# A change to a kernel

A Trainium2 kernel in raw Bass. Each change is traced through the code before it is run; then its result is given, and at the end why.

## The inputs

From the reference program:

~~~python
D_MODEL = 1024
BATCH = 1
SEQ = 512
DEPTH = 1
DEC_BATCH = 1
DEC_SEQ = 1024
PAST_LEN = 128
H_RET = 8
DK_RET = 64
DV_RET = 64
RET_CHUNK = 128
H_MLA = 4
MLA_Q_RANK = 256
MLA_KV_RANK = 128
MLA_NOPE = 128
MLA_ROPE = 64
MLA_V = 128
Q_BLOCK = 128
ROPE_BASE = 10000.0
D_MIX = H_RET * DV_RET + H_MLA * MLA_V
D_IN = 2 * H_RET * DK_RET + 2 * H_RET * DV_RET + MLA_Q_RANK + MLA_KV_RANK + MLA_ROPE
N_GROUPS = 4
EXPERTS_PER_GROUP = 8
N_EXPERTS = N_GROUPS * EXPERTS_PER_GROUP
TOP_K = 2
D_EXPERT = 512
MOE_BLOCK = 128
EPS = 1e-6
kernel_name = 'hymba_retnet_mla_hmoe_encoder'
_drawn_inputs = setup_inputs
def setup_inputs(seed: int = 0) -> dict:
    key = jax.random.key(seed)
    ks = jax.random.split(key, 20)
    f32 = jnp.float32
    nrm = lambda k, shape, scale: jax.random.normal(k, shape, f32) * scale
    base_decay = -(5.0 + jnp.arange(H_RET, dtype=f32)) * math.log(2.0)
    return {
        'x_prompt': nrm(ks[0], (BATCH, SEQ, D_MODEL), 1.0),
        'x_sample': nrm(ks[1], (DEC_BATCH, DEC_SEQ, D_MODEL), 1.0),
        'g_mix': 1.0 + nrm(ks[2], (DEPTH, D_MODEL), 0.01),
        'w_in': nrm(ks[3], (DEPTH, D_MODEL, D_IN), D_MODEL ** -0.5),
        'ret_log_decay': base_decay[None, None, :] + nrm(ks[4], (DEPTH, 2, H_RET), 0.1),
        'ret_gn_g': 1.0 + nrm(ks[5], (DEPTH, H_RET * DV_RET), 0.01),
        'mla_q_norm_g': 1.0 + nrm(ks[6], (DEPTH, MLA_Q_RANK), 0.01),
        'w_q_up': nrm(ks[7], (DEPTH, MLA_Q_RANK, H_MLA * (MLA_NOPE + MLA_ROPE)), MLA_Q_RANK ** -0.5),
        'mla_kv_norm_g': 1.0 + nrm(ks[8], (DEPTH, MLA_KV_RANK), 0.01),
        'w_kv_up': nrm(ks[9], (DEPTH, MLA_KV_RANK, H_MLA * (MLA_NOPE + MLA_V)), MLA_KV_RANK ** -0.5),
        'w_out': nrm(ks[10], (DEPTH, D_MIX, D_MODEL), D_MIX ** -0.5),
        'g_ffn': 1.0 + nrm(ks[11], (DEPTH, D_MODEL), 0.01),
        'w_router_group': nrm(ks[12], (DEPTH, D_MODEL, N_GROUPS), D_MODEL ** -0.5),
        'w_router_expert': nrm(ks[13], (DEPTH, D_MODEL, N_EXPERTS), D_MODEL ** -0.5),
        'w_exp_gate': nrm(ks[14], (DEPTH, N_EXPERTS, D_MODEL, D_EXPERT), D_MODEL ** -0.5),
        'w_exp_up': nrm(ks[15], (DEPTH, N_EXPERTS, D_MODEL, D_EXPERT), D_MODEL ** -0.5),
        'w_exp_down': nrm(ks[16], (DEPTH, N_EXPERTS, D_EXPERT, D_MODEL), D_EXPERT ** -0.5),
        'g_final': 1.0 + nrm(ks[17], (D_MODEL,), 0.01),
    }
def setup_inputs(seed=0):
    import zlib
    import numpy as np
    out = dict(_drawn_inputs(seed))
    spreads = {}
    factors = {'g_mix': 3.03,
     'ret_gn_g': 5.763,
     'mla_q_norm_g': 8.0,
     'mla_kv_norm_g': 7.256,
     'g_ffn': 3.097,
     'g_final': 5.744}
    for name, (base, spread) in spreads.items():
        noise = np.random.default_rng([zlib.crc32(name.encode()), seed]).standard_normal(out[name].shape)
        drawn = base * np.exp(spread * noise) if base else spread * noise
        out[name] = __import__('jax').numpy.asarray(drawn.astype(out[name].dtype))
    for name, factor in factors.items():
        out[name] = (out[name] * factor).astype(out[name].dtype)
    return out
~~~

## The kernel

This version passes the check below. Parts that the changes do not touch are left out, as marked.

~~~python
from contextlib import ExitStack
import numpy as np
import concourse.bass as bass
from concourse import mybir
F32 = mybir.dt.float32
F32R = mybir.dt.float32r
BF16 = mybir.dt.bfloat16
I32 = mybir.dt.int32
U32 = mybir.dt.uint32
ALU = mybir.AluOpType
ACT = mybir.ActivationFunctionType
AX = mybir.AxisListType
P = 128
D = 1024
KD = D // P
SEQS = ((0, 4), (4, 8))
TILES = 12
TOK = TILES * P
HR, DR = 8, 64
RW = HR * DR
HM, NOPE, ROPE, VD = 4, 128, 64, 128
# ... lines 22 to 28 left out
class Steps:
    def __init__(self, eng, sem, per):
        self.eng, self.sem, self.per, self.base, self.n = eng, sem, per, 0, 0
    def begin(self, i):
        self.base, self.n = i * self.per, 0
    def end(self):
        assert self.n == self.per, (self.n, self.per)
    def done(self, ins):
        ins.then_inc(self.sem, 1)
        self.n += 1
    def settle(self):
        self.eng.wait_ge(self.sem, self.base + self.n)
    def chain(self, ins):
        self.done(ins)
        self.settle()
def pairs(eng, tiles, body):
    for half in (0, 1):
        body(0, half, False)
    with eng.Fori(1, tiles // 2 - 1) as r:
        for half in (0, 1):
            body(r, half, False)
    for half in (0, 1):
        body(tiles // 2 - 1, half, half == 1)
def settle_waits(eng, tick):
    eng.sem_inc(tick, 1)
def three_passes(pe, out, st_hi, st_lo, mv_hi, mv_lo, first, last):
    pe.matmul(out, st_hi, mv_hi, start=first, stop=False)
    pe.matmul(out, st_hi, mv_lo, start=False, stop=False)
    return pe.matmul(out, st_lo, mv_hi, start=False, stop=last)
def phase_sems(nc, ctx):
    sems = []
    def clear():
        nc.clear_and_free_semaphores(sems)
        nc.all_engine_barrier()
    ctx.callback(clear)
    return sems
def phase_sem(nc, sems, name):
    sems.append(nc.alloc_semaphore(name))
    return sems[-1]
def phase_project(nc, x_all, w_in, g_mix, g_q, g_kv, rope, ident_d, log_decay, gn_g, dist_d, index_d, span_d, mid, mixT, w_cat, absorb, shared):
    with ExitStack() as ctx:
        def sb(name, shape, dt=F32):
            return ctx.enter_context(nc.sbuf_tensor("a_" + name, shape, dt))
        sems = phase_sems(nc, ctx)
        def sem(name):
            return phase_sem(nc, sems, "a_" + name)
# ... lines 75 to 97 left out
        index, rate, wk = sb("index", [P, 4]), sb("rate", [P, 2, HR]), sb("wk", [P, 2, HR])
# ... lines 99 to 115 left out
        bank = [ctx.enter_context(nc.psum_tensor(f"a_p{i}", [P, 512], F32)) for i in range(8)]
# ... lines 117 to 138 left out
        s_ps, s_sc, s_o, s_osq, s_var, s_ort, s_rs, s_nrm = (
# ... lines 140 to 149 left out
        for first, tiles in SEQS:
# ... lines 151 to 159 left out
        block = ctx.enter_context(nc.Block())
        @block.sync
        def _(sp):
# ... lines 163 to 177 left out
            def load_kv(t):
# ... lines 179 to 181 left out
                else:
                    sp.wait_ge(s_o, t - 1)
# ... lines 184 to 197 left out
            sp.dma_start(index[:], index_d).then_inc(s_tabs, 16)
# ... lines 199 to 213 left out
            for t in range(N):
                if t == 4:
                    sp.wait_ge(s_o, 3)
# ... lines 217 to 257 left out
        def _(pe):
# ... lines 259 to 307 left out
            def outputs(t):
# ... lines 309 to 321 left out
                ins.then_inc(s_o, 1)
# ... lines 323 to 412 left out
        def _(act):
# ... lines 414 to 498 left out
            def square_out(t):
                act.wait_ge(s_o, t + 1)
# ... lines 501 to 572 left out
        def _(dve):
# ... lines 574 to 588 left out
            def center(t):
# ... lines 590 to 593 left out
                nc.vector.tensor_reduce(vm[:], v3, AX.X, ALU.add).then_inc(s_vm, 1)
                dve.wait_ge(s_vm, t + 1)
                nc.vector.scalar_tensor_tensor(out=v3, in0=vm[:].unsqueeze(2).broadcast_to([P, HR, DR]),
                                               scalar=-1.0 / DR, in1=v3, op0=ALU.mult, op1=ALU.add).then_inc(s_vc, 1)
# ... lines 598 to 632 left out
            def scan(t, part):
# ... lines 634 to 636 left out
                for i in due:
# ... lines 638 to 640 left out
                    if t == N - 1:
                        dve.wait_ge(s_qrot, part + 1)
# ... lines 643 to 650 left out
                    nc.vector.tensor_tensor(st[b][rows], st[b][rows], tmp, ALU.add).then_inc(s_scan, 1)
            def key_weights():
                dve.wait_ge(s_exps, 1)
                nc.vector.tensor_scalar(wk[:], wk[:], float(DR) ** -0.5, None, ALU.mult).then_inc(s_wk, 1)
            def decays():
                for h in range(HR):
# ... lines 657 to 660 left out
                    nc.vector.scalar_tensor_tensor(out=dmat[:, h % 2, h // 2, :], in0=dist[:, 1],
                                                   scalar=rate[:, 1, h:h + 1], in1=dtmp, op0=ALU.mult,
                                                   op1=ALU.add).then_inc(s_lin, 1)
                dve.wait_ge(s_dm, HR)
                nc.vector.tensor_scalar(dmat[:], dmat[:], float(DR) ** -0.5, None, ALU.mult).then_inc(s_wk, 1)
# ... lines 666 to 675 left out
            def decayed(t, odd):
                dve.wait_ge(s_ps, 2 * t + odd + 1)
                dve.wait_ge(s_wk, 2)
                if t:
                    dve.wait_ge(s_o, t)
# ... lines 681 to 684 left out
            def weigh_queries(t, r):
                dve.wait_ge(s_qd, 2 * t + r + 1)
                if t:
                    dve.wait_ge(s_o, t)
# ... lines 689 to 692 left out
            def latent(t):
# ... lines 694 to 715 left out
                nc.vector.tensor_tensor(both, kr1[:].unsqueeze(1).broadcast_to([P, 2, DR]),
                                        kr2[:].unsqueeze(1).broadcast_to([P, 2, DR]), ALU.add).then_inc(s_ctok, 1)
            def spread(t):
# ... lines 719 to 721 left out
                nc.vector.tensor_reduce(var[:], o_sb.rearrange("p (h d) -> p h d", h=HR), AX.X,
                                        ALU.add).then_inc(s_var, 1)
# ... lines 724 to 745 left out
            for first, tiles in SEQS:
                nc.vector.memset(st[first][0:DR], 0.0)
                nc.vector.memset(st[first + tiles - 1][DR:P], 0.0).then_inc(s_zero, 1)
# ... lines 749 to 795 left out
def out_piece(shared, table, k, c):
    first = table[k][c] * 512
    return shared[:, first:first + 512]
def phase_latent(nc, mid, w_cat, w_out, rope, ident_d, mixT, absorb, shared):
    SCALE = float(NOPE + ROPE) ** -0.5
    with ExitStack() as ctx:
        def sb(name, shape, dt=F32):
            return ctx.enter_context(nc.sbuf_tensor("c_" + name, shape, dt))
        sems = phase_sems(nc, ctx)
        def sem(name):
            return phase_sem(nc, sems, "c_" + name)
# ... lines 807 to 813 left out
        v_hi, v_lo = sb("v_hi", [P, TILES, P], F32R), sb("v_lo", [P, TILES, P], F32R)
# ... lines 815 to 817 left out
        pT3_hi, pT3_lo = sb("pT_hi", [P, 8, 512], F32R), sb("pT_lo", [P, 8, 512], F32R)
# ... lines 819 to 829 left out
        pt = ctx.enter_context(nc.psum_tensor("c_pt", [P, 1024], F32))
        po = ctx.enter_context(nc.psum_tensor("c_po", [P, 512], F32))
# ... lines 832 to 840 left out
        s_q, s_qhi, s_qlo = sem("q"), sem("qhi"), sem("qlo")
# ... lines 842 to 845 left out
        s_pt, s_phi, s_plo = sem("pt"), sem("phi"), sem("plo")
        s_o, s_oev, s_ost = sem("o"), sem("oev"), [sem("ost0"), sem("ost1")]
        groups = [(0, h, 0) for h in range(HM)] + [(1, h, b) for h in range(HM) for b in (1, 2)]
        NG_ = len(groups)
        units = [(s, h, b, j) for s, h, b in groups for j in range(4)]
        NU = len(units)
        halves = [SEQS[s][1] // 4 for s, _, _, _ in units]
        done = [sum(halves[:u]) for u in range(NU + 1)]
# ... lines 854 to 871 left out
        block = ctx.enter_context(nc.Block())
        @block.sync
        def _(sp):
# ... lines 875 to 878 left out
            def load_out(i):
# ... lines 880 to 884 left out
                first = RW + i * P if i < HM else (i - HM) * P
                sp.dma_start(o_raw[i % 2], w_out[first:first + P, :]).then_inc(s_oraw[i % 2], 16)
            def keep_out(g):
                _, h, b = groups[g]
                sp.wait_ge(s_oev, g + 1)
# ... lines 890 to 920 left out
            sp.wait_ge(s_ost[0], 16 * NG_ // 2)
            sp.wait_ge(s_ost[1], 16 * NG_ // 2)
# ... lines 923 to 935 left out
        def _(pe):
# ... lines 937 to 950 left out
            def queries(g):
# ... lines 952 to 963 left out
                ins.then_inc(s_q, 1)
# ... lines 965 to 1011 left out
            def scores(u):
                s, h, b, j = units[u]
                g = u // 4
                first, tiles = SEQS[s]
# ... lines 1016 to 1019 left out
                pe.wait_ge(s_clo, first + tiles)
# ... lines 1021 to 1030 left out
            def transposes(u, part):
                pe.wait_ge(s_pn, u + 1)
                for i, c in list(enumerate(banks(u)))[part]:
                    if bank_free(u, i):
                        pe.wait_ge(s_plo, bank_free(u, i))
# ... lines 1036 to 1041 left out
            def weigh(g, part):
                s, h, b = groups[g]
                first, tiles = SEQS[s]
                pe.wait_ge(s_plo, done[4 * g + 4])
                if g:
                    pe.wait_ge(s_oev, g)
                else:
                    pe.wait_ge(s_turn, 1)
                pe.wait_ge(s_vlo, 1 if s == 0 else 3)
                for k in range(4 * part, 4 * part + 4):
# ... lines 1052 to 1066 stand in the diff
                elif u in (3, 5, 7, 9):
                    turn((u + 1) // 2)
                elif u in (4, 6):
# ... lines 1070 to 1105 left out
            for u in range(NU):
                if u + 2 < NU:
# ... lines 1108 to 1110 left out
                if u >= 4 and u % 4 == 0:
                    weigh(u // 4 - 1, 0)
                transposes(u, slice(0, 1))
                if u > 4 * HM and u % 4 == 0:
                    aside(u + 1)
# ... lines 1116 to 1124 stand in the diff
                act.wait_ge(s_ct[t % 3], 16 * (t // 3 + 1))
                cols = slice(t * P, (t + 1) * P)
                x3 = stage[t % 3].rearrange("p (k i) -> p k i", k=4)
# ... lines 1128 to 1137 left out
            def take_queries(g):
                act.wait_ge(s_q, g + 1)
# ... lines 1140 to 1159 left out
            def split_mix(k):
                act.wait_ge(s_oraw[k % 2], 16 * (k // 2 + 3))
                act.wait_ge(s_q, 11 if k == 0 else 12)
                if k >= 2:
                    act.wait_ge(s_f, 8)
                for c in range(2):
                    ins = nc.scalar.copy(out_piece(shared, OUT_HI, k, c), o_raw[k % 2][:, c * 512:(c + 1) * 512])
                ins.then_inc(s_ohi, 1)
# ... lines 1168 to 1182 left out
            def take_hi(u, part):
                g, j = u // 4, u % 4
                for i, c in list(enumerate(banks(u)))[part]:
                    act.wait_ge(s_pt, done[u] + i + 1)
                    if g:
                        act.wait_ge(s_o, weighed[g] - (1 if g > HM and i == 0 else 0))
# ... lines 1189 to 1191 left out
            def take_out(g):
                act.wait_ge(s_o, weighed[g + 1])
                if g >= 2:
                    act.wait_ge(s_ost[g % 2], 16 * (g // 2))
                nc.scalar.copy(oT[:, g % 2, :], po[:]).then_inc(s_oev, 1)
            def prepare(u):
# ... lines 1198 to 1216 left out
                elif u in (10, 11):
                    take_queries(u - 6)
                elif u in (12, 14):
# ... lines 1220 to 1227 stand in the diff
                elif u % 4 == 1 and 21 <= u <= 41:
                    take_fold((u - 17) // 8, (u - 17) // 4 % 2)
                elif u == 16:
# ... lines 1231 to 1257 left out
            for u in range(NU):
                if u + 1 < NU:
# ... lines 1260 to 1262 left out
                take_hi(u, slice(0, 1))
                if u > 4 * HM and u % 4 == 0:
                    aside(u + 1)
                if u >= 4 and u % 4 == 0:
# ... lines 1267 to 1274 stand in the diff
            def take_m(c):
                cols = slice(c * 512, (c + 1) * 512)
                dve.wait_ge(s_mhi, c + 1)
# ... lines 1278 to 1280 left out
            def take_values(b):
                dve.wait_ge(s_v, 2 * b + 2)
                nc.vector.tensor_copy(v_lo[:, 4 * b:4 * b + 4, :].rearrange("p t d -> p (t d)"),
# ... lines 1284 to 1288 left out
            def rotate(n):
# ... lines 1290 to 1306 left out
                nc.vector.tensor_tensor(rot[:, n % 2, :, :, DR:2 * DR], part1, part2, ALU.add).then_inc(s_rot, 1)
# ... lines 1308 to 1315 left out
            def split_mix(k):
                dve.wait_ge(s_ohi, HM + k + 1)
                for c in range(2):
                    ins = nc.vector.tensor_tensor(out_piece(shared, OUT_LO, k, c), o_raw[k % 2][:, c * 512:(c + 1) * 512],
                                                  out_piece(shared, OUT_HI, k, c).bitcast(F32), ALU.subtract)
                ins.then_inc(s_olo, 1)
# ... lines 1322 to 1330 left out
            def normalize(u):
# ... lines 1332 to 1336 left out
                if u >= 2:
                    dve.wait_ge(s_pt, done[u - 1])
                nc.vector.tensor_scalar(pn_sb[u % 2][:, 0:S], p_sb[u % 2][:, 0:S], share[:, one], None,
                                        ALU.mult).then_inc(s_pn, 1)
            def take_lo(u):
                j = u % 4
                for i, c in enumerate(banks(u)):
                    dve.wait_ge(s_phi, done[u] + i + 1)
                    nc.vector.tensor_tensor(pT3_lo[:, 4 * i:4 * i + 4, j * P:(j + 1) * P],
                                            pt[:, c * 512:(c + 1) * 512].rearrange("p (k i) -> p k i", k=4),
                                            pT3_hi[:, 4 * i:4 * i + 4, j * P:(j + 1) * P].bitcast(F32),
                                            ALU.subtract).then_inc(s_plo, 1)
            def prepare(u):
# ... lines 1350 to 1370 left out
                    take_queries(u // 4 + 1)
                if u % 4 == 0 and 16 <= u <= 44:
# ... lines 1373 to 1380 stand in the diff
                                    ALU.subtract).then_inc(s_wlo, 1)
            dve.wait_ge(s_whi, 2)
# ... lines 1383 to 1400 left out
            for u in range(NU):
                normalize(u)
                if u:
                    take_lo(u - 1)
                if u + 2 < NU:
# ... lines 1406 to 1413 stand in the diff
MORE = 2 * ROWS // (P + 1)
AHEAD = 5
# ... lines 1416 to 1418 left out
def raw_span(j):
    return slice(2048 * (j % 2), 2048 * (j % 2 + 1))
KB = 1024
SHARED_WORDS, SPLIT_WORDS, PLAIN_WORDS = 16384, 11264, 25536
class Map:
# ... lines 1424 to 1438 left out
    def add(self, shape, dt=F32):
# ... lines 1440 to 1445 left out
class Experts:
    def __init__(self, shared, split, plain, sem):
# ... lines 1448 to 1457 left out
        sb = place.add
        self.ident = sb([P, P])
        self.g_row, self.eps = sb([P, D]), sb([P, 1])
        self.lists = sb([P, NE, 2], I32)
        self.late = [sb([P, 2], I32) for _ in range(2)]
        self.code = [sb([P, 1], I32) for _ in range(2)]
        self.gate = [sb([P, 1]) for _ in range(2)]
# ... lines 1465 to 1476 stand in the diff
        cols = raw_span(j)
        eng.copy(self.w_hi[j // 2][:, cols], self.raw[:, j // 2, cols]).then_inc(self.s_whi[j], 1)
    def lower(self, eng, j, n):
        eng.wait_ge(self.s_whi[j], n + 1)
        cols = raw_span(j)
        eng.tensor_tensor(self.w_lo[j // 2][:, cols], self.raw[:, j // 2, cols],
                          self.w_hi[j // 2][:, cols].bitcast(F32), ALU.subtract).then_inc(self.s_wlo[j], 1)
def phase_mix(nc, block, sems, shared, split, plain, acc, ex, mixT, x_all, g_ffn, w_rg, w_re, ident_d, route_d, blocks_d, x_mid,
              h_rows, table, s_tick, s_tock, w_exp):
    with ExitStack() as ctx:
        def sem(name):
            return phase_sem(nc, sems, "d_" + name)
        halves, place = Map(split, 0), Map(plain, ex.end)
        sb = place.add
# ... lines 1491 to 1501 left out
        before, ones = route[:, 2 * NE:2 * NE + P], route[:, 2 * NE + P:]
# ... lines 1503 to 1510 left out
        hot = sb([P, 3, NE])
        seen = sb([P, NE])
        prod = sb([P, NE])
        place_, spot = sb([P, 2]), sb([P, 2])
        spot_i = sb([P, 2, 2], I32)
        entry = sb([P, 2, 2, 2], I32)
# ... lines 1517 to 1522 stand in the diff
        po = [acc[:, 1024 * i:1024 * (i + 1)] for i in range(2)]
        pt = acc[:, 2048:3072]
        pr, pp = acc[:, 3072:3584], acc[:, 3584:4096]
        s_const, s_init, s_zero = sem("const"), sem("init"), sem("zero")
        s_in, s_xr = ([sem(f"{n}{i}") for i in range(2)] for n in ("in", "xr"))
        s_mhi, s_mlo, s_po, s_x2, s_sq, s_root, s_rstd, s_h = (
            sem(n) for n in ("mhi", "mlo", "po", "x2", "sq", "root", "rstd", "h"))
# ... lines 1530 to 1536 stand in the diff
            sp.dma_start(mx[:, 0, :], mixT[0]).then_inc(s_in[0], 16)
            sp.dma_start(xr[:, 0, :], x_all[0]).then_inc(s_xr[0], 16)
# ... lines 1539 to 1545 left out
            def tile(r, half, last):
                t = 2 * r + half
                if not last:
                    behind = not (isinstance(r, int) and r == 0 and half == 0)
                    if behind:
                        sp.wait_ge(s_mlo, t)
                        sp.wait_ge(s_const, 112)
                    sp.dma_start(mx[:, 1 - half, :], mixT[t + 1]).then_inc(s_in[1 - half], 16)
                    if behind:
# ... lines 1555 to 1562 stand in the diff
        @block.gpsimd
        def _(pool):
            nc.gpsimd.memset(eps[:], EPS).then_inc(s_init, 1)
            spare = empty[:].rearrange("p (m n a) -> p m n a", n=P, a=2)
            nc.gpsimd.iota(spare[:, :, :, 0], pattern=[[0, ROWS * NE // P // P], [1, P]], base=ROWS,
                           channel_multiplier=0)
            nc.gpsimd.iota(spare[:, :, :, 1], pattern=[[0, ROWS * NE // P // P], [0, P]], base=0,
# ... lines 1570 to 1575 stand in the diff
            pool.dma_start(table.rearrange("(p n) a -> p (n a)", p=P), empty[:]).then_inc(s_tab[1], 16)
            pool.wait_ge(s_tab[1], 16)
            def tile(r, half, last):
                t = 2 * r + half
                pool.wait_ge(s_x2, t + 1)
                settle_waits(pool, s_tick)
                pool.dma_start(x_mid[t], x2[:, half, :]).then_inc(s_keep[half], 16)
                pool.wait_ge(s_h, t + 1)
                settle_waits(pool, s_tick)
                pool.dma_start(h_rows[t], h_sb[:, half, :]).then_inc(s_keep[half], 16)
                if not (isinstance(t, int) and t == 0):
                    enter(t - 1, 1 - half)
            def enter(t, half):
                pool.wait_ge(s_spot, t + 1)
                settle_waits(pool, s_tick)
                for c in range(2):
                    pool.indirect_dma_start(out=table, out_offset=bass.IndirectOffsetOnAxis(
# ... lines 1593 to 1601 stand in the diff
            def project(t, half):
                pe.wait_ge(s_mlo, t + 1)
                pe.wait_ge(s_x2, t - 1 if not isinstance(t, int) else max(0, t - 1))
                for b in range(2):
                    for k in range(KD):
                        rows = slice(k * P, (k + 1) * P)
                        ins = three_passes(pe, po[half][:, b * 512:(b + 1) * 512], mT_hi[:, half, rows],
# ... lines 1609 to 1611 left out
            project(0, 0)
            pe.wait_ge(s_const, 112)
            def place_in_queue(t):
# ... lines 1615 to 1624 stand in the diff
                    for j in range(4):
                        k = 4 * b + j
                        ins = pe.transpose(pt[:, k * P:(k + 1) * P], x2[:, half, k:D:KD], ident[:])
                    ins.then_inc(s_ht, 1)
                if not (isinstance(t, int) and t == 0):
# ... lines 1630 to 1632 left out
                if isinstance(t, int) and t == 0:
                    pe.wait_ge(s_wr, 1)
                for k in range(KD):
                    ins = pe.matmul(pr[:, 0:NG + NE], hT[:, k * P:(k + 1) * P], w_r[:, k, :],
# ... lines 1637 to 1644 stand in the diff
            def split(t, r, half):
                act.wait_ge(s_in[half], 16 * (r + 1))
                act.wait_ge(s_po, t - 1 if not isinstance(t, int) else max(0, t - 1))
                nc.scalar.copy(mT_hi[:, half, :], mx[:, half, :]).then_inc(s_mhi, 1)
            split(0, 0, 0)
            split(1, 0, 1)
# ... lines 1651 to 1656 left out
            def tile(r, half, last):
# ... lines 1658 to 1670 left out
                nc.scalar.activation(part[:], odds[:], ACT.Exp).then_inc(s_part, 1)
            pairs(act, TILES, tile)
            act.wait_ge(s_po, TILES)
# ... lines 1674 to 1676 left out
        def _(dve):
            def split(t, half):
                dve.wait_ge(s_mhi, t + 1)
                nc.vector.tensor_tensor(mT_lo[:, half, :], mx[:, half, :], mT_hi[:, half, :].bitcast(F32),
                                        ALU.subtract).then_inc(s_mlo, 1)
            split(0, 0)
            dve.wait_ge(s_const, 112)
            nc.vector.tensor_tensor(w_r[:], w_r[:], g_col[:].unsqueeze(2).broadcast_to([P, KD, NG + NE]),
                                    ALU.mult).then_inc(s_wr, 1)
            nc.vector.memset(g8[:], -NEVER)
            nc.vector.memset(seen[:], 0.0)
            dve.wait_ge(s_init, 3)
# ... lines 1689 to 1695 stand in the diff
                for c in range(2):
                    nc.vector.tensor_tensor(pen[:] if c else prod[:], hot[:, c, :], pp[:, 0:NE], ALU.mult)
                queue_steps.chain(nc.vector.tensor_tensor(seen[:], seen[:], hot[:, 2, :], ALU.add))
# ... lines 1699 to 1706 stand in the diff
                                                                 in1=share[:, 0:1], op0=ALU.add, op1=ALU.mult))
                dve.wait_ge(s_tab[half], 16 * t)
                if again:
                    nc.vector.tensor_scalar(entry[:, half, :, 0], entry[:, half, :, 0], float(2 * P), None, ALU.add)
                nc.vector.reciprocal(entry_share[:, half, 0, 1:2], share[:, 1:2])
                queue_steps.chain(nc.vector.tensor_copy(spot_i[:, half, :], spot[:]))
                nc.vector.tensor_tensor(entry_share[:, half, 1, 1:2], entry_share[:, half, 0, 1:2], part[:, NG:],
                                        ALU.mult)
                nc.vector.tensor_copy(pen[:, 0:1], spot[:, 0:1]).then_inc(s_spot, 1)
                queue_steps.end()
            def tile(r, half, last):
# ... lines 1718 to 1722 left out
                nc.vector.tensor_tensor(x2[:, half, :], po[half], xr[:, half, :], ALU.add).then_inc(s_x2, 1)
# ... lines 1724 to 1726 left out
                nc.vector.scalar_tensor_tensor(out=h_sb[:, half, :], in0=x2[:, half, :], scalar=rstd[:, 0:1],
                                               in1=g_row[:], op0=ALU.mult, op1=ALU.mult).then_inc(s_h, 1)
# ... lines 1729 to 1734 left out
                settle_waits(dve, s_tock)
                steps.chain(nc.vector.max(g8max[:], g8[:]))
                settle_waits(dve, s_tock)
# ... lines 1738 to 1745 left out
                settle_waits(dve, s_tock)
                steps.chain(nc.vector.max(e8[:], lem[:]))
                settle_waits(dve, s_tock)
                steps.chain(nc.vector.max_index(e8i[:], e8[:], lem[:]))
                steps.chain(nc.vector.tensor_copy(ef[:], e8i[:, 0:2]))
                for c in range(2):
                    ins = nc.vector.tensor_scalar(hot[:, c, :], e_id, ef[:, c:c + 1], None, ALU.is_equal)
                steps.chain(ins)
                nc.vector.tensor_tensor(hot[:, 2, :], hot[:, 0, :], hot[:, 1, :], ALU.add).then_inc(s_hot, 1)
                nc.vector.tensor_scalar(odds[:, 0:NG], g8[:, 0:NG], g8max[:, 0:1], None, ALU.subtract)
                nc.vector.tensor_tensor(odds[:, NG:], e8[:, 1:2], e8[:, 0:1], ALU.subtract).then_inc(s_odds, 1)
                steps.end()
            pairs(dve, TILES, tile)
# ... lines 1759 to 1765 stand in the diff
            dve.wait_ge(s_count, 1)
            tail.chain(nc.vector.tensor_scalar(many_i[:], pp[:, 0:NE], 1.0, 1.0, ALU.max, ALU.subtract))
            tail.chain(nc.vector.tensor_scalar(many_i[:], many_i[:], 7, None, ALU.logical_shift_right))
            tail.chain(nc.vector.tensor_copy(many[:], many_i[:]))
            tail.chain(nc.vector.tensor_tensor_scan(incl[:], ones[:, 0:NE], many[:], 0.0, ALU.mult, ALU.add))
            shape = [P, MORE + AHEAD, NE]
            tail.chain(nc.vector.tensor_tensor(upto[:], incl[:].unsqueeze(1).broadcast_to(shape),
                                               step_no[:].unsqueeze(2).broadcast_to(shape), ALU.is_le))
            nc.vector.tensor_reduce(who[:], upto[:], AX.X, ALU.add)
            tail.chain(nc.vector.tensor_tensor(uses[:], upto[:], many[:].unsqueeze(1).broadcast_to(shape), ALU.mult))
            nc.vector.tensor_reduce(gone[:], uses[:], AX.X, ALU.add)
            tail.chain(nc.vector.tensor_scalar(who[:], who[:], float(NE - 1), None, ALU.min))
            tail.chain(nc.vector.tensor_tensor(base[:], step_no[:], gone[:], ALU.subtract))
            tail.chain(nc.vector.tensor_scalar(base[:], base[:], 1.0, float(P), ALU.add, ALU.mult))
            nc.vector.tensor_copy(blocks[:, 0, NE:], who[0:1, :])
            nc.vector.tensor_scalar(blocks[:, 1, NE:], base[0:1, :], float(ROWS - P), None, ALU.min)
            tail.chain(nc.vector.tensor_scalar(many_i[:, 0:1], incl[:, NE - 1:NE], float(NE + 1), None, ALU.add))
# ... lines 1783 to 1790 stand in the diff
            return phase_sem(nc, sems, "e_" + name)
        ident, w_hi, w_lo, raw = ex.ident, ex.w_hi, ex.w_lo, ex.raw
        lists, late, code, xg, y_sb, gate = ex.lists, ex.late, ex.code, ex.xg, ex.y_sb, ex.gate
        xT_hi, xT_lo, act_g, h_sb = ex.xT_hi, ex.xT_lo, ex.act_g, ex.h_sb
        hT_hi, hT_lo, g_row, eps = ex.hT_hi, ex.hT_lo, ex.g_row, ex.eps
        ssq, root, rstd = ex.ssq, ex.root, ex.rstd
        blocks, n_pairs = ex.blocks, ex.n_pairs
        x_sum = [raw[:, t // 4, (t % 4) * D:(t % 4 + 1) * D] for t in range(TILES)]
        junk = act_g[:].bitcast(BF16)
        py, px = acc[:, 0:1024], acc[:, 2048:3072]
# ... lines 1801 to 1804 left out
        s_lists, s_copied, s_coded = sem("lists"), sem("copied"), sem("coded")
        s_late, s_xg, s_store = ([sem(f"{n}{i}") for i in range(2)] for n in ("late", "xg", "store"))
        s_gate, s_up, s_y = ex.s_gate, ex.s_up, ex.s_y
        s_silu, s_h, s_ht, s_hhi, s_hlo = (sem(n) for n in ("silu", "h", "ht", "hhi", "hlo"))
# ... lines 1809 to 1815 left out
        def each_block(eng, body):
            for half in range(2):
                body(0, half)
            eng.wait_ge(ex.s_pairs, 1)
# ... lines 1820 to 1823 left out
        def _(sp):
            sp.wait_ge(s_normed, TILES)
            sp.dma_start(g_row[:], g_final.partition_broadcast(P)).then_inc(s_const, 16)
            def load(n, e, pieces):
                for j in pieces:
                    sp.wait_ge(s_wlo[j], n)
                    sp.dma_start(raw[:, j // 2, span(j)], w_exp[j // 2][e][:, span(j)]).then_inc(s_raw[j], 16)
# ... lines 1831 to 1847 left out
            for j in range(6):
                sp.dma_start(raw[:, j // 2, span(j)].rearrange("p (t n) -> p t n", t=2),
                             x_mid[2 * j:2 * j + 2].rearrange("t p n -> p t n")).then_inc(s_xmid[j], 16)
# ... lines 1851 to 1853 left out
            sp.wait_ge(s_kept, 16 * TILES)
        @block.gpsimd
        def _(pool):
            x_rows = x_mid.rearrange("t p n -> (t p) n")
            by_place = table.rearrange("(r x) a -> r (x a)", x=NE)
            def gather_rows(half, index):
                pool.indirect_dma_start(out=xg[half][:], out_offset=None, in_=h_rows,
                                        in_offset=bass.IndirectOffsetOnAxis(ap=index, axis=0),
                                        bounds_check=ROWS - 1, oob_is_err=False).then_inc(s_xg[half], 16)
            def add_rows(n, half, index):
                pool.wait_ge(s_ya, n + 1)
                pool.wait_ge(s_yd, n + 1)
                settle_waits(pool, s_tick)
                pool.indirect_dma_start(out=x_rows, out_offset=bass.IndirectOffsetOnAxis(ap=index, axis=0),
                                        in_=y_sb[half][:], in_offset=None, bounds_check=ROWS - 1,
                                        oob_is_err=False, compute_op=ALU.add).then_inc(s_store[half], 16)
            def list_late(half, n):
# ... lines 1871 to 1881 stand in the diff
                    pool.wait_ge(s_ya, n - 1)
                    pool.wait_ge(s_yd, n - 1)
                nc.gpsimd.tensor_copy(gate[half], lists[:, n, 1:2].bitcast(F32)).then_inc(s_copied, 1)
                pool.wait_ge(s_xt, 2 * n + 2)
                settle_waits(pool, s_tick)
                if n + 2 < NE - 2:
                    gather_rows(half, lists[:, n + 2, 0:1])
                else:
                    pool.wait_ge(ex.s_pairs, 1)
                    list_late(half, n + 2)
                    pool.wait_ge(s_late[half], 16)
                    settle_waits(pool, s_tick)
# ... lines 1894 to 1898 left out
            nc.gpsimd.tensor_copy(code[1], lists[:, NE - 3, 0:1]).then_inc(s_coded, 1)
            pool.wait_ge(s_coded, 1)
            with pool.Fori(NE // 2 - 1, pair_count(pool)) as r:
                for half in range(2):
# ... lines 1903 to 1906 left out
                    settle_waits(pool, s_tick)
# ... lines 1908 to 1914 left out
                    settle_waits(pool, s_tick)
# ... lines 1916 to 1921 left out
        def _(pe):
# ... lines 1923 to 1948 left out
            def turn_hidden(n):
                pe.wait_ge(s_h, n + 1)
# ... lines 1951 to 1957 left out
            def step(r, half):
                n = 2 * r + half
                pe.wait_ge(s_xlo, 2 * (n + 1))
                pe.wait_ge(s_h, n)
# ... lines 1962 to 1976 left out
        def _(act):
            def split(j, n):
                ex.upper(nc.scalar, j, n)
# ... lines 1980 to 2029 left out
        def _(dve):
            def split(j, n):
                ex.lower(nc.vector, j, n)
# ... lines 2033 to 2045 left out
            def hidden(n):
                dve.wait_ge(s_silu, n + 1)
                dve.wait_ge(s_up, n + 1)
                nc.vector.tensor_tensor(h_sb[:], act_g[:], pu[:], ALU.mult).then_inc(s_h, 1)
# ... lines 2050 to 2054 left out
            def step(r, half):
                n = 2 * r + half
                again = not (isinstance(r, int) and n == 0)
                if again:
                    split(0, n)
                    hidden(n - 1)
                rows_lo(n)
                if again:
                    split(1, n)
# ... lines 2064 to 2069 stand in the diff
                        late(0)
                else:
                    take_y(n - 2, r - 1, half)
# ... lines 2073 to 2117 left out
def build(nc, d, out):
# ... lines 2119 to 2122 left out
    x_mid = scratch("x_mid", (TILES, P, D))
    h_rows = scratch("h_rows", (ROWS, D))
    table = scratch("table", (NE * ROWS, 2), I32)
    with ExitStack() as ctx:
        s_tick, s_tock = (ctx.enter_context(nc.semaphore(n)) for n in ("tick", "tock"))
        shared = ctx.enter_context(nc.sbuf_tensor("shared", [P, SHARED_WORDS], F32R))
        with nc.sbuf_tensor("absorb", [P, W_VT], F32) as absorb:
            phase_project(nc, d["x"], d["w_in"], d["g_mix"], d["g_q"], d["g_kv"], d["rope"], d["ident"], d["log_decay"],
                          d["gn_g"], d["dist"], d["index"], d["spans"], mid, mixT, d["w_cat"], absorb, shared)
            phase_latent(nc, mid, d["w_cat"], d["w_out"], d["rope"], d["ident"], mixT, absorb, shared)
        w_exp = [d[n].rearrange("e (p k) n -> e p (k n)", p=P) for n in ("w_gate", "w_up", "w_down")]
        sems = phase_sems(nc, ctx)
        split = ctx.enter_context(nc.sbuf_tensor("split", [P, SPLIT_WORDS], F32R))
        plain = ctx.enter_context(nc.sbuf_tensor("plain", [P, PLAIN_WORDS], F32))
# ... lines 2137 to 2147 stand in the diff
    nc = _bacc.Bacc("TRN2", target_bir_lowering=False, num_devices=1)
    x = np.concatenate([np.asarray(inputs["x_prompt"])[0], np.asarray(inputs["x_sample"])[0]], 0)
    arrays = {"x": x.reshape(TILES, P, D), "g_final": inputs["g_final"], **tables()}
# ... lines 2151 to 2161 left out
~~~

## The check

Each version is built for the chip and then run in the instruction-level simulator with its race detector on. The run must end, and the outputs must be finite and agree with the reference within bounds. A version can fail by a data race, a semaphore race, a deadlock, NaN or inf, wrong values, a read of memory that it has not written, or a refusal by the build. The simulator fills memory that was never written with NaN and refuses most reads of bytes that still belong to an earlier tile.

## Change 1, to the kernel above

~~~diff
--- before.py
+++ after.py
@@ -1052,15 +1052,6 @@
                     ins = three_passes(pe, po[:], v_hi[:, first + k, :], v_lo[:, first + k, :],
                                        pT3_hi[:, k, :], pT3_lo[:, k, :], k == 0, k == tiles - 1)
                 ins.then_inc(s_o, 1)
-            def weigh_last(pair):
-                first, tiles = SEQS[groups[NG_ - 1][0]]
-                pe.wait_ge(s_plo, done[NU - 2 + 2 * pair])
-                pe.wait_ge(s_oev, NG_ - 1)
-                cols = slice(256 * pair, 256 * (pair + 1))
-                for k in range(tiles):
-                    ins = three_passes(pe, po[:, cols], v_hi[:, first + k, :], v_lo[:, first + k, :],
-                                       pT3_hi[:, k, cols], pT3_lo[:, k, cols], k == 0, k == tiles - 1)
-                ins.then_inc(s_o, 1)
             def prepare(u):
                 if u in (0, 1):
                     rotary(u + 2)
@@ -1116,9 +1107,8 @@
                     weigh(u // 4 - 1, 1)
                 transposes(u, slice(1, 2))
                 prepare(u)
-                if u == NU - 2:
-                    weigh_last(0)
-            weigh_last(1)
+            for part in range(2):
+                weigh(NG_ - 1, part)
         @block.scalar
         def _(act):
             def split_tile(t):
@@ -1220,8 +1210,8 @@
                     take_values(u // 2 - 5)
                 if u in (14, 22, 30, 38):
                     split_out(u // 8 - 1)
-                elif u in (39, 42):
-                    split_mix((39, 42).index(u))
+                elif u in (39, 42, 45, 46):
+                    split_mix((39, 42, 45, 46).index(u))
             def aside(u):
                 if u % 4 == 0 and 20 <= u <= 40:
                     take_queries(u // 4 + 1)
@@ -1267,8 +1257,6 @@
                     take_out(u // 4 - 1)
                 take_hi(u, slice(1, 2))
                 prepare(u)
-            split_mix(2)
-            split_mix(3)
             take_out(NG_ - 1)
         @block.vector
         def _(dve):
@@ -1373,8 +1361,8 @@
                     take_fold((u - 16) // 8, (u - 16) // 4 % 2)
                 if u in (14, 22, 30, 38):
                     split_out(u // 8 - 1)
-                elif u in (39, 42):
-                    split_mix((39, 42).index(u))
+                elif u in (39, 42, 45, 46):
+                    split_mix((39, 42, 45, 46).index(u))
             nc.vector.memset(key_lo[DR:P, 1, :].bitcast(F32), 0.0).then_inc(s_zero, 1)
             dve.wait_ge(s_whi, 1)
             nc.vector.tensor_tensor(w_lo[:, 0:W_VT], absorb[:], w_hi[:, 0:W_VT].bitcast(F32),
@@ -1406,8 +1394,6 @@
                     peak(u + 2)
                 prepare(u)
             take_lo(NU - 1)
-            split_mix(2)
-            split_mix(3)
 NE, NG, EPG = 32, 4, 8
 FE = 512
 ROWS = TILES * P
@@ -1465,12 +1451,13 @@
         self.ssq, self.root, self.rstd = sb([P, TILES]), sb([P, TILES]), sb([P, TILES])
         self.blocks = sb([1, 2, NBLK], I32)
         self.n_pairs = sb([1, 2], I32)
+        self.first = sb([P, 2], I32)
         self.end = place.next
         self.s_raw = [sem(f"raw{j}") for j in range(6)]
         self.s_whi = [sem(f"whi{j}") for j in range(6)]
         self.s_wlo = [sem(f"wlo{j}") for j in range(6)]
         self.s_gate, self.s_up, self.s_y = sem("gate"), sem("up"), sem("y")
-        self.s_pairs = sem("pairs")
+        self.s_pairs, self.s_first = sem("pairs"), sem("first")
     def upper(self, eng, j, n):
         eng.wait_ge(self.s_raw[j], 16 * (n + 1))
         eng.wait_ge((self.s_gate, self.s_up, self.s_y)[j // 2], n)
@@ -1517,6 +1504,8 @@
         entry_share = entry.bitcast(F32)
         odds, part = sb([P, NG + 1]), sb([P, NG + 1])
         share = sb([P, 2])
+        spots, match, places, row_id = sb([P, 2]), sb([P, 2, P]), sb([P, P]), sb([P, 1])
+        mine, found = sb([P, 2]), sb([P, 2])
         many_i, many, incl = sb([P, NE], I32), sb([P, NE]), sb([P, NE])
         step_no = sb([P, MORE + AHEAD])
         who, gone, base = (sb([P, MORE + AHEAD]) for _ in range(3))
@@ -1530,7 +1519,7 @@
         s_ht, s_htev, s_r, s_rev, s_hot, s_pp, s_spot = (sem(n) for n in ("ht", "htev", "r", "rev", "hot", "pp", "spot"))
         s_keep = [sem("keep0"), sem("keep1")]
         s_tab = [sem("tab0"), sem("tab1")]
-        s_steps, s_wr = sem("steps"), sem("wr")
+        s_steps, s_wr, s_match, s_matched = sem("steps"), sem("wr"), sem("match"), sem("matched")
         s_d, s_q, s_odds, s_part, s_count = sem("d"), sem("q"), sem("odds"), sem("part"), sem("count")
         @block.sync
         def _(sp):
@@ -1555,8 +1544,8 @@
                         sp.wait_ge(s_x2, t)
                         sp.wait_ge(s_const, 112)
                     sp.dma_start(xr[:, 1 - half, :], x_all[t + 1]).then_inc(s_xr[1 - half], 16)
-                if isinstance(r, int) and t in (1, TILES - 2):
-                    for j in range(3) if t == 1 else range(3, 6):
+                if isinstance(r, int) and t == 1:
+                    for j in range(6):
                         sp.dma_start(raw[:, j // 2, raw_span(j)],
                                      w_exp[j // 2][0][:, raw_span(j)]).then_inc(ex.s_raw[j], 16)
             pairs(sp, TILES, tile)
@@ -1570,6 +1559,10 @@
                            channel_multiplier=0).then_inc(s_zero, 1)
             nc.gpsimd.iota(entry[:, :, :, 0], pattern=[[-P, 2], [0, 2]], base=0,
                            channel_multiplier=1).then_inc(s_init, 1)
+            nc.gpsimd.iota(places[:], pattern=[[1, P]], base=1, channel_multiplier=0,
+                           allow_small_or_imprecise_dtypes=True)
+            nc.gpsimd.iota(row_id[:], pattern=[[0, 1]], base=-ROWS, channel_multiplier=1,
+                           allow_small_or_imprecise_dtypes=True)
             nc.gpsimd.iota(step_no[:], pattern=[[1, MORE + AHEAD]], base=0, channel_multiplier=0,
                            allow_small_or_imprecise_dtypes=True).then_inc(s_init, 1)
             pool.wait_ge(s_zero, 1)
@@ -1593,9 +1586,17 @@
                         ap=spot_i[:, half, c:c + 1], axis=0), in_=entry[:, half, c, :],
                         in_offset=None).then_inc(s_tab[half], 16)
             pairs(pool, TILES, tile)
-            enter(TILES - 1, 1)
             for half in range(2):
                 pool.wait_ge(s_keep[half], 16 * TILES)
+        def enter_last(pool):
+            pool.wait_ge(s_spot, TILES)
+            settle_waits(pool, s_tick)
+            for c in range(2):
+                pool.indirect_dma_start(out=table, out_offset=bass.IndirectOffsetOnAxis(
+                    ap=spot_i[:, 1, c:c + 1], axis=0), in_=entry[:, 1, c, :],
+                    in_offset=None).then_inc(s_tab[1], 16)
+        def entered(pool):
+            for half in range(2):
                 pool.wait_ge(s_tab[half], 16 * TILES + 16 * half)
         @block.tensor
         def _(pe):
@@ -1615,10 +1616,17 @@
                 pe.wait_ge(s_hot, t + 1)
                 pe.matmul(pp[:, 0:NE], before, hot[:, 2, :], start=True, stop=False)
                 pe.matmul(pp[:, 0:NE], ones, seen[:], start=False, stop=True).then_inc(s_pp, 1)
+            def match_places(t):
+                pe.wait_ge(s_match, t + 1)
+                for e in range(2):
+                    ins = pe.matmul(pp[:, 64 + e:65 + e], match[:, e, :], row_id[:], start=True, stop=True)
+                ins.then_inc(s_matched, 1)
             def tile(r, half, last):
                 t = 2 * r + half
                 if not last:
                     project(t + 1, 1 - half)
+                if not (isinstance(r, int) and r == 0):
+                    match_places(t - 2)
                 pe.wait_ge(s_x2, t + 1)
                 pe.wait_ge(s_htev, 2 * t)
                 for b in range(2):
@@ -1637,8 +1645,11 @@
                                     start=k == 0, stop=k == KD - 1)
                 ins.then_inc(s_r, 1)
             pairs(pe, TILES, tile)
+            match_places(TILES - 2)
             place_in_queue(TILES - 1)
+            match_places(TILES - 1)
             pe.wait_ge(s_spot, TILES + 1)
+            pe.wait_ge(ex.s_first, 1)
             pe.matmul(pp[:, 0:NE], ones, seen[:], start=True, stop=True).then_inc(s_count, 1)
         @block.scalar
         def _(act):
@@ -1689,7 +1700,7 @@
             dve.wait_ge(s_tab[1], 16)
             split(1, 1)
             steps = Steps(dve, s_d, 11)
-            queue_steps = Steps(dve, s_q, 6)
+            queue_steps = Steps(dve, s_q, 9)
             def queue(t, half, again):
                 queue_steps.begin(t)
                 dve.wait_ge(s_pp, t + 1)
@@ -1699,8 +1710,21 @@
                 for c in range(2):
                     ins = nc.vector.tensor_reduce(place_[:, c:c + 1], pen[:] if c else prod[:], AX.X, ALU.add)
                 queue_steps.chain(ins)
+                nc.vector.tensor_scalar(spots[:], place_[:], 1.0, None, ALU.add)
                 queue_steps.chain(nc.vector.scalar_tensor_tensor(out=spot[:], in0=place_[:], scalar=float(NE),
                                                                  in1=ef[:], op0=ALU.mult, op1=ALU.add))
+                queue_steps.chain(nc.vector.tensor_scalar(mine[:], hot[:, 0, 0:2], spots[:, 0:1], None, ALU.mult))
+                queue_steps.chain(nc.vector.scalar_tensor_tensor(out=mine[:], in0=hot[:, 1, 0:2], scalar=spots[:, 1:2],
+                                                                 in1=mine[:], op0=ALU.mult, op1=ALU.add))
+                if isinstance(t, int) and t == 0:
+                    queue_steps.chain(nc.vector.memset(found[:], float(ROWS)))
+                else:
+                    dve.wait_ge(s_matched, t)
+                    nc.vector.tensor_tensor(found[:], found[:], pp[:, 64:66], ALU.add)
+                    queue_steps.chain(nc.vector.tensor_scalar(row_id[:], row_id[:], float(P), None, ALU.add))
+                for e in range(2):
+                    ins = nc.vector.tensor_scalar(match[:, e, :], places[:], mine[:, e:e + 1], None, ALU.is_equal)
+                ins.then_inc(s_match, 1)
                 dve.wait_ge(s_part, t + 1)
                 queue_steps.chain(nc.vector.tensor_reduce(share[:, 0:1], part[:, 0:NG], AX.X, ALU.add))
                 queue_steps.chain(nc.vector.scalar_tensor_tensor(out=share[:, 1:2], in0=part[:, NG:], scalar=1.0,
@@ -1759,7 +1783,9 @@
             queue(TILES - 1, 1, True)
             dve.wait_ge(s_spot, TILES)
             nc.vector.tensor_copy(prod[:, 0:1], spot[:, 0:1]).then_inc(s_spot, 1)
-            for j in range(4):
+            dve.wait_ge(s_matched, TILES)
+            nc.vector.tensor_tensor(ex.first[:], found[:], pp[:, 64:66], ALU.add).then_inc(ex.s_first, 1)
+            for j in range(2):
                 ex.lower(nc.vector, j, 0)
         def count_blocks(dve):
             tail = Steps(dve, s_steps, 0)
@@ -1783,8 +1809,9 @@
             tail.chain(nc.vector.tensor_scalar(many_i[:, 0:1], many_i[:, 0:1], 1, None, ALU.logical_shift_right))
             nc.vector.tensor_copy(n_pairs[:, 0:1], many_i[0:1, 0:1])
             nc.vector.tensor_scalar(n_pairs[:, 1:2], many_i[0:1, 0:1], -1.0, None, ALU.add).then_inc(ex.s_pairs, 1)
-        return s_h, count_blocks
-def phase_experts(nc, block, sems, split, plain, acc, ex, w_exp, h_rows, table, s_tick, x_mid, g_final, out, s_normed, count_blocks):
+        return s_h, count_blocks, enter_last, entered
+def phase_experts(nc, block, sems, split, plain, acc, ex, w_exp, h_rows, table, s_tick, x_mid, g_final, out, s_normed, count_blocks,
+                  enter_last, entered):
     KF = FE // P
     with ExitStack() as ctx:
         def sem(name):
@@ -1871,11 +1898,15 @@
                 row = pool.value_load(blocks[0:1, 1, bass.ds(n, 1)], min_val=0, max_val=ROWS - P)
                 e = pool.value_load(blocks[0:1, 0, bass.ds(n, 1)], min_val=0, max_val=NE - 1)
                 pool.dma_start(late[half][:], by_place[bass.ds(row, P), bass.ds(2 * e, 2)]).then_inc(s_late[half], 16)
+            pool.wait_ge(ex.s_first, 1)
+            settle_waits(pool, s_tick)
+            gather_rows(0, ex.first[:, 0:1])
+            enter_last(pool)
+            gather_rows(1, ex.first[:, 1:2])
+            entered(pool)
             pool.dma_start(lists.rearrange("p e a -> p (e a)"), by_place[0:P, :]).then_inc(s_lists, 16)
             pool.wait_ge(s_lists, 16)
             settle_waits(pool, s_tick)
-            for half in range(2):
-                gather_rows(half, lists[:, half, 0:1])
             for n in range(NE - 2):
                 half = n % 2
                 if n >= 2:
@@ -2064,6 +2095,8 @@
                     split(2, n)
                     split(3, n)
                 else:
+                    split(2, 0)
+                    split(3, 0)
                     count_blocks(dve)
                 if isinstance(r, int):
                     if n:
@@ -2137,11 +2170,11 @@
         ex = Experts(shared, split, plain, lambda name: phase_sem(nc, sems, "e_" + name))
         acc = ctx.enter_context(nc.psum_tensor("acc", [P, 4096], F32))
         block = ctx.enter_context(nc.Block())
-        s_normed, count_blocks = phase_mix(
+        s_normed, count_blocks, enter_last, entered = phase_mix(
             nc, block, sems, shared, split, plain, acc, ex, mixT, d["x"], d["g_ffn"], d["w_rg"], d["w_re"], d["ident"],
             d["route"], d["blocks"], x_mid, h_rows.rearrange("(t p) n -> t p n", p=P), table, s_tick, s_tock, w_exp)
         phase_experts(nc, block, sems, split, plain, acc, ex, w_exp, h_rows, table, s_tick, x_mid, d["g_final"], out,
-                      s_normed, count_blocks)
+                      s_normed, count_blocks, enter_last, entered)
 def kernel(**inputs):
     import concourse.bacc as _bacc
     from concourse.bass_utils import run_bass_kernel_spmd as _run
~~~

### Trace

1. Hunks in order.
- `weigh_last` removed; PE ends `phase_latent` with `weigh(NG_-1, 0/1)`: `po`, `s_plo`, `s_oev`, `s_o`.
- ACT and DVE `split_mix(2)`, `split_mix(3)` move from the tail to u = 45, 46: `o_raw`, `shared`, `s_oraw`, `s_ohi`, `s_olo`.
- New SBUF `ex.first`, `spots`, `match`, `places`, `row_id`, `mine`, `found`; new semaphores `s_first`, `s_match`, `s_matched`.
- SP loads all six `raw` pieces at t = 1.
- Pool iotas write `places` and `row_id`; `enter(TILES-1, 1)` becomes `enter_last`, the `s_tab` waits become `entered`.
- PE `match_places` writes `pp[:, 64:66]`; the count matmul waits `s_first`.
- DVE `queue` grows from 6 to 9 steps; `ex.first` is written at the end; `lower(2,0)`, `lower(3,0)` move to the expert phase.
- Pool gathers the first two blocks by `ex.first`.

2. `weigh(11, part)`. NU = 48 and `done[48]` = 16·1 + 32·2 = 80. `take_lo` raises `s_plo` once per bank and runs through `take_lo(NU - 1)`, so 80 is reachable if `banks(u)` has `halves[u]` entries; `banks` is left out. The wait `s_oev >= 11` comes from `take_out(10)` at u = 44. Part 0 covers k = 0..3 with start at k = 0, part 1 covers k = 4..7 with stop at k = 7. `s_o` gains two, as with the two `weigh_last` calls, so `weighed[12]` is still met. The removed waits on `s_plo` and `s_oev` have stronger or equal counterparts in `weigh`.

3. `split_mix(2)` at u = 45 and `split_mix(3)` at u = 46. ACT waits `s_oraw[k%2] >= 64`, `s_q >= 12`, `s_f >= 8`. The last `take_queries` is `aside(40)` with g = 11 and the last ACT `take_fold` is at u = 44, so both counts arrive before u = 45. DVE waits `s_ohi >= HM + k + 1` = 7 and 8, which ACT supplies in the same units. The waits inside `load_out` are left out.

4. `raw` loads at t = 1. In the old code pieces 3..5 were held until t = 10. Does `raw` alias something still live at t = 1? The placement of `raw` (lines 1448 to 1457) is left out, so this place yields no finding from the printed lines.

5. Step count. Old chains: `seen`, `place_`, `spot`, `share[0]`, `share[1]`, `spot_i` = 6. Added: two on `mine`, one on `found` or `row_id` = 9, matching `Steps(dve, s_q, 9)`.

6. First writers. `places` and `row_id` come from Pool iotas with no increment; the next iota raises `s_init` to 3 and DVE has `dve.wait_ge(s_init, 3)`. Each Q7 core runs its queue in order on its own partitions, so the `step_no` completion on all eight cores follows them. `spots` has no increment, but the chained `spot` instruction and its settle stand before the `mine` read. `found` is set by memset at t = 0 and read at t = 1 after settles. `hot` is rewritten only later on DVE.

7. Values. `row_id` = p − 1536 + 128·t at `match_places(t)`. `queue(t)` waits `s_matched >= t`, adds tile t−1's result, then advances `row_id`, chained before `match` raises `s_match`. A matched place ends at 1536 + (128t + p − 1536), the token row; an unmatched one stays at 1536, which `bounds_check=ROWS - 1` skips. `ex.first` is an I32 write of an exact float sum, and DVE reads one PSUM input.

8. Liveness. PE tile t: `match_places(t-2)` needs `s_match >= t-1` from `queue(t-2)`, which needs `s_pp >= t-1` from `place_in_queue(t-2)` in PE tile t−1, and `s_matched >= t-2` from PE tile t−1. For t = 2: `queue(0)`, no `s_matched` wait. Tail: `match_places(10)`, `place_in_queue(11)`, `match_places(11)`; `queue(11)` needs `s_matched >= 11`, already given. `s_first` needs 12. The calls inside tiles (lines 1630 to 1632, 1729 to 1734) are left out; the tails place them one tile behind. The chain has no cycle on these lines.

9. Bank of `pp`. `pp = acc[:, 3584:4096]` is bytes 14336 to 16384, the whole of bank 7. `pp[:, 0:NE]` and `pp[:, 64:66]` share it on all four quadrants. The Trainium skill, page "PSUM — Partial Sum Buffer", states that two engines on one bank and quadrant at once collide even on disjoint columns. Each pair is taken in turn.
- `match_places(t)` against DVE reads of `pp[:, 0:NE]` in `queue(t)`: `s_match >= t+1` is raised after the chain on `seen`, which follows those reads. Closed by `pe.wait_ge(s_match, t + 1)`.
- `match_places(t)` against `found += pp[:, 64:66]` in `queue(t)`: the read precedes the chained `row_id` add and the `s_match` increment. Ordered the same way.
- `place_in_queue(t)` against that read in `queue(t)`: `s_pp >= t+1` stands at the head of `queue`.
- `place_in_queue(t+1)` against it: `s_hot >= t+2` comes later in the DVE stream than `queue(t)`, given the tail order `pairs(...)`, `queue(TILES-1)`; the printed code already depends on this for columns 0:32.
- `match_places(t-1)` against `queue(t)` reads of 0:32: matmuls complete in program order per the Trainium skill, page "TensorE: Matmul & The Clock Gate", and `match_places(t-1)` is issued in tile t+1 before `place_in_queue(t)`, so `s_pp` covers it.
- Tail: `match_places(11)` waits `s_match >= 12`; after that DVE touches no `pp` until `dve.wait_ge(s_matched, TILES)`. The count matmul waits `s_first`, raised by that last read.
Written-bits: every match matmul has `start=True, stop=True` and never falls between the two matmuls of `place_in_queue`; a later `start=True` clears bits and leaves columns 64:66 intact.

10. `match` rewrite in `queue(t)` against the PE read for t−1, and `row_id` likewise: `dve.wait_ge(s_matched, t)` closes both.

11. Early gather. `gather_rows(0, ex.first[:, 0:1])` reads `h_rows` after `s_keep[half] >= 16 * TILES` = 192 (6 tiles × 2 DMAs × 16), kept in the mix-phase Pool code. It writes `xg[0]`. `s_tab[0]` reaches 6·32 = 192 and `s_tab[1]` 16 + 192 = 208 once `enter_last` lands, equal to `16*12 + 16*half`. The `lists` load follows `entered`. One wait left the front of the gathers: `s_tab` no longer precedes them, and they read no `table` bytes. In `enter_last`, tile 9's pair on `s_tab[1]` was awaited by `dve.wait_ge(s_tab[half], 16 * t)` at t = 11 (176) before `s_spot` reached 12.

12. Moved `lower(2,0)`, `lower(3,0)`. They run in step n = 0 after `rows_lo(0)`, waiting `s_whi[2]`, `s_whi[3] >= 1`. PE needs `s_wlo[2..3]` only for the up matmul after `s_xlo >= 2`, already raised. The ACT `upper` calls are left out. Space: the new tiles in `plain` come to about 396 words per partition by their shapes; the total cannot be formed from the printed lines.

13. Weighing. No printed line yields a fault. The riskiest new access is the PE write to `pp[:, 64:66]` in a bank DVE reads, closed by `s_match`, `s_pp` and `s_first`. The open risks are the unseen placement of `raw` in step 4 and the room in `plain`. The forecast is a pass.

Verdict before the run: it passes the check (chance of passing: 66 in 100).

### Result

The version passed the check. It also gave the right result on a Trainium2 chip.

## Why change 1 passed

A near version failed with a data race:

~~~text
PsumBankConflict: PSUM bank conflict (core 0): DVE READ(acc) and the earlier PE WRITE(acc) both use PSUM bank 7, partitions 0-31, and nothing orders them: the earlier instruction is PE instruction #4318 and engine DVE is only synchronized with PE instructions through #4316.
Prior Instruction I-8886 :  PE Matmult out=[dt.float32@acc_set+3649:[[4096, 128], [1, 1]]] in=[dt.float32@plain_set+24880:[[25536, 128], [1, 1]], dt.float32@plain_set+24624:[[25536, 128], [1, 128]]] start_tensor_calc=True stop_tensor_calc=True tile_size=(128, 128) tile_position=(0, 0)  update:S[d_matched]++1
[cut]
~~~

From that version to this one (the hunks that bear on the fault; 6 others are left out):

~~~diff
--- before.py
+++ after.py
@@ -1660,8 +1646,9 @@
                 ins.then_inc(s_r, 1)
             pairs(pe, TILES, tile)
+            match_places(TILES - 2)
             place_in_queue(TILES - 1)
-            match_places(TILES - 2)
             match_places(TILES - 1)
             pe.wait_ge(s_spot, TILES + 1)
+            pe.wait_ge(ex.s_first, 1)
             pe.matmul(pp[:, 0:NE], ones, seen[:], start=True, stop=True).then_inc(s_count, 1)
         @block.scalar
~~~

The weakest place is PSUM bank 7. `pp = acc[:, 3584:4096]` fills that bank, PE now writes `pp[:, 64:66]` in `match_places`, and DVE reads `pp[:, 0:NE]` in `queue`. The deciding rule comes from the message and agrees with the Trainium skill, page "PSUM — Partial Sum Buffer": two engines on one bank and quadrant must be ordered, even on disjoint columns.

The tail order keeps it: `match_places(TILES - 2)` is issued before `place_in_queue(TILES - 1)`. Matmuls complete in program order, so `dve.wait_ge(s_pp, t + 1)` at t = 11 also covers the match writes of tile 10.

The near version had the two calls swapped. Its message names a write at `acc_set+3649`, which is 3584 + 65, the e = 1 matmul that raises `d_matched`, as #4318, while DVE was synchronized through #4316. The gap of two fits the two match matmuls following the one that raises `s_pp`. The reader is cut from the message; it is likely the first read of `pp[:, 0:NE]` in `queue(11)`, which stands before `dve.wait_ge(s_matched, t)`.

The added `pe.wait_ge(ex.s_first, 1)` orders the count matmul after the last read of `pp[:, 64:66]`; its absence alone is not run.

The trace in hindsight. Step 9 decided it: `s_pp` covers `match_places(t-1)` because that call precedes `place_in_queue(t)`; step 8 set down the tail order.

Step 12 is not shown false, but "PE needs `s_wlo[2..3]` only for the up matmul" rests on left-out lines, and SP's `load` also waits `s_wlo[j]`. Step 6 states the map "on its own partitions" loosely; all three iotas cover the same [P, ·] range, so it holds. Step 11 is false at "One wait left the front of the gathers": `pool.wait_ge(s_lists, 16)` also no longer precedes the first two gathers, which is harmless because they take their index from `ex.first` and not from `lists`. The new tiles that step 12 puts at about 396 words sum to 393 by their printed shapes.

Steps 2, 3, 8, 9 (calls inside tiles) and 12 rested on left-out lines. The result settles the `raw` placement of step 4 and the room in `plain`.

To carry over. When a change adds a matmul into spare columns of a PSUM bank that another engine reads, check for each such read, in the loop and in the tail, that a semaphore which the reading engine waits on at or before the read is raised by the last matmul that writes that bank before it, or by a later one, or that something else orders the read after that matmul.
